# A change to a kernel

A Trainium2 kernel in Tile for eight cores. Each change is traced through the code before it is run; then its result is given, and at the end why.

## The inputs

From the reference program:

~~~python
D_MODEL = 1024
BATCH = 1
SEQ = 2048
DEPTH = 1
CHUNK = 64
Q_BLOCK = 128
HEAD_DIM = 64
D_MIX = D_MODEL
A_HEADS = 8
A_WIDTH = A_HEADS * HEAD_DIM
A_KV_DIM = HEAD_DIM
IDX_HEADS = 4
IDX_DIM = 64
TOPK_MAX = 256
B_HEADS = 8
B_KV_HEADS = 2
B_GROUP = B_HEADS // B_KV_HEADS
B_WIDTH = B_HEADS * HEAD_DIM
WINDOW = 128
WIN_CHUNKS = WINDOW // CHUNK
N_ALIBI = A_HEADS + B_HEADS
ALPHA = (2 * DEPTH) ** 0.25
BETA = (8 * DEPTH) ** -0.25
LN_EPS = 1e-5
SPLITS = (A_WIDTH, A_KV_DIM, A_KV_DIM, A_WIDTH, IDX_HEADS * IDX_DIM, IDX_DIM, IDX_HEADS,
          B_WIDTH, B_KV_HEADS * HEAD_DIM, B_KV_HEADS * HEAD_DIM, B_WIDTH)
IN_COLS = sum(SPLITS)
V_SLICES = (2, 9)
kernel_name = "hybrid_dsa_swa_sink_deepnorm"
_drawn_inputs = setup_float32
def setup_float32(seed: int = 0) -> dict:
    key = jax.random.key(0)
    k_x, k_in, k_out, k_sink, k_g, k_b = jax.random.split(key, 6)
    x = jax.random.normal(k_x, (BATCH, SEQ, D_MODEL), jnp.float32)
    col_scale = np.concatenate([np.full((s,), BETA if i in V_SLICES else 1.0, np.float32)
                                for i, s in enumerate(SPLITS)])
    w_in = (jax.random.normal(k_in, (DEPTH, D_MODEL, IN_COLS), jnp.float32)
            * (D_MODEL ** -0.5) * jnp.asarray(col_scale))
    w_out = jax.random.normal(k_out, (DEPTH, D_MIX, D_MODEL), jnp.float32) * (D_MIX ** -0.5) * BETA
    sinks = jax.random.normal(k_sink, (DEPTH, B_HEADS), jnp.float32) * 0.5
    ln_g = 1.0 + 0.02 * jax.random.normal(k_g, (DEPTH, D_MODEL), jnp.float32)
    ln_b = 0.02 * jax.random.normal(k_b, (DEPTH, D_MODEL), jnp.float32)
    return {"x": x, "w_in": w_in, "w_out": w_out, "sinks": sinks, "ln_g": ln_g, "ln_b": ln_b}
def setup_float32(seed=0):
    import zlib
    import numpy as np
    out = dict(_drawn_inputs(seed))
    spreads = {}
    factors = {}
    for name, (base, spread) in spreads.items():
        noise = np.random.default_rng([zlib.crc32(name.encode()), seed]).standard_normal(out[name].shape)
        drawn = base * np.exp(spread * noise) if base else spread * noise
        out[name] = __import__('jax').numpy.asarray(drawn.astype(out[name].dtype))
    for name, factor in factors.items():
        out[name] = (out[name] * factor).astype(out[name].dtype)
    return out
def setup_inputs():
    return {k: jnp.asarray(v).astype(jnp.bfloat16) for k, v in setup_float32(0).items()}
~~~

## The kernel

This version passes the check below. Parts that the changes do not touch are left out, as marked.

~~~python
import math
from statistics import NormalDist
import numpy as np
import ml_dtypes
import concourse.bass as bass
import concourse.tile as tile
from concourse import mybir
from concourse.kernels.custom_comms.mesh import tile_mesh_einops_device
from concourse.libnrt import PhysicalAddress, get_dma_mask_from_physical
from concourse.replica_groups import logical_to_physical_core_id
BF = mybir.dt.bfloat16
F32 = mybir.dt.float32
ACTF = mybir.ActivationFunctionType
ALU = mybir.AluOpType
AX = mybir.AxisListType
bf = ml_dtypes.bfloat16
GROUP = [list(range(8))]
NP = 8
PEN = 2.0 ** 60
CLIP = 0.75
DELTA = 4.0
EPSZ = 2.0 ** -100
SLOPES = np.array([2.0 ** (-8.0 * (i + 1) / 16) for i in range(16)], dtype=np.float32)
SLA, SLB = SLOPES[0::2], SLOPES[1::2]
ALPHA = float(2 ** 0.25)
NEG = -1e18
PIECES = [[(0, 512), (512, 1024)], [(0, 256), (256, 512), (512, 768), (768, 1024)]]
HO = [0, 2, 4, 6, 1, 3, 5, 7]
def input_shard_spec():
    return {}
def split3(v):
    h = v.astype(bf)
    m = (v - h.astype(np.float32)).astype(bf)
    l = (v - h.astype(np.float32) - m.astype(np.float32)).astype(bf)
    return h, m, l
def host_consts():
# ... lines 37 to 107 left out
    sm = np.tile(np.array([1, -1, 0, 1, 2, 3, 4, 5, 6, 7, 8], np.float32)[None], (128, 1))
# ... lines 109 to 112 left out
def kernel(tc, ins, outs):
    nc = tc.nc
    C = {k: nc.inline_tensor(v, name="cst_" + k) for k, v in host_consts().items()}
# ... lines 116 to 119 left out
    SYNC = mybir.DependencyInfo(mybir.DependencyClass.Sync, mybir.DependencyReason.DATA)
# ... lines 121 to 128 left out
    ):
        def psa():
            return PSA.tile([128, 512], F32, name="ps")
        def psl():
            return PSL.tile([128, 2, 512], F32, name="pl")
        def psbf():
            t = PSA.tile([128, 512], F32, name="ps")
            return t[:].bitcast(BF).rearrange("p (k c) -> p k c", k=8)
        wv = w_in.rearrange("(k p) c -> p k c", p=128)
        early = P.tile([128, 7168], BF, name="early")
        xk = early[:, 0:2048].rearrange("p (a d) -> p a d", a=2)
        def loadw(name, c0, n, o=None):
            if o is None:
                tl = P.tile([128, 8, n], BF, name=name)[:]
            else:
                tl = early[:, o:o + 8 * n].rearrange("p (k c) -> p k c", k=8)
            return tl, nc.sync.dma_start(out=tl, in_=wv[:, :, c0:c0 + n])
        ident = P.tile([128, 128], BF, name="ident")
# ... lines 147 to 151 left out
        xq = P.tile([128, 2, 1024], BF, name="xq")
# ... lines 153 to 156 left out
        e2 = P.tile([128, 8, 16], BF, name="e2")
        eb = P.tile([128, 64], BF, name="eb")
        qa = P.tile([128, 8, 256], BF, name="qa")
        R1 = P.tile([128, 8, 2, 256], BF, name="R1")
# ... lines 161 to 164 left out
        big = {0: P.tile([128, 4096], BF, name="big0"), 1: P.tile([128, 4096], BF, name="big1"),
               2: P.tile([128, 8192], BF, name="big2")}
        WOFF = {0: (0, 0), 1476: (1, 0), 640: (2, 0), 2244: (2, 4096)}
        bulk = []
        def loadbig(c0):
            u, o = WOFF[c0]
            v = big[u][:, o:o + 4096].rearrange("p (k c) -> p k c", k=8)
            bulk.append(nc.sync.dma_start(out=v, in_=wv[:, :, c0:c0 + 512]))
            return v
# ... lines 174 to 180 left out
        tq = P.tile([128, 2], F32, name="tq")
        bulk.append(nc.sync.dma_start(out=tq[:], in_=C["tq"][bass.ds(pid, 1), :, :].rearrange("o p c -> (o p) c")))
        ebl = P.tile([64, 128], F32, name="ebl")
        bulk.append(nc.sync.dma_start(out=ebl[:], in_=C["ebl"][bass.ds(pid, 1), :, :].rearrange("o p c -> (o p) c")))
        wo = P.tile([128, 8, 1024], BF, name="wo")
        bulk.append(nc.sync.dma_start(out=wo[:, 0:4, :], in_=w_out[0:512, :].rearrange("(k p) c -> p k c", p=128)))
        bulk.append(nc.sync.dma_start(out=wo[:, 4:8, :], in_=w_out[512:1024, :].rearrange("(k p) c -> p k c", p=128)))
        lg = P.tile([128, 1024], BF, name="lg")
        lb = P.tile([128, 1024], BF, name="lb")
        bulk.append(nc.sync.dma_start(out=lg[:], in_=ins["ln_g"][0:1, :].broadcast_to([128, 1024])))
        bulk.append(nc.sync.dma_start(out=lb[:], in_=ins["ln_b"][0:1, :].broadcast_to([128, 1024])))
        vis = P.tile([128, 16], F32, name="vis")
        nc.gpsimd.dma_start(out=vis[:], in_=C["vis"][:, :])
        tab = P.tile([128, 8, 2], F32, name="tab")
        nc.gpsimd.dma_start(out=tab[:], in_=C["tab"].rearrange("p (c t) -> p c t", t=2))
        sm = P.tile([128, 11], F32, name="sm")
        nc.gpsimd.dma_start(out=sm[:], in_=C["sm"][:, :])
        tsel = P.tile([128, 128], BF, name="tsel")
        nc.vector.memset(tsel[:], 0.0)
        nc.gpsimd.dma_start(out=tsel[0:18, :], in_=C["tsel"][:, :])
        tie = P.tile([128, 2048], BF, name="tie")
        nc.vector.memset(tie[:], 0.0)
        nc.gpsimd.dma_start(out=tie[0:18, :], in_=C["tie"][:, :])
        sk = P.tile([128, 4], BF, name="sk")
        for u in range(2):
            nc.gpsimd.dma_start(out=sk[64 * u:64 * u + 64, :], in_=ins["sinks"][0:1, u::2].broadcast_to([64, 4]))
        Z = P.tile([128, 2, 5], F32, name="Z")
        nc.gpsimd.memset(Z[:, :, 1:2], 0.0)
        skc = P.tile([128, 4], F32, name="skc")
        skn = P.tile([128, 4], F32, name="skn")
        onef = P.tile([128, 1], F32, name="onef")
# ... lines 212 to 215 left out
        for j in range(3):
            nc.gpsimd.tensor_tensor(skn[:, 0:1], skn[:, 0:1], skn[:, j + 1:j + 2], ALU.add)
        for t in range(2):
            nc.gpsimd.tensor_scalar(Z[:, t, 4:5], skn[:, 0:1], 4.0, None, ALU.add)
        warm = P.tile([128, 1], F32, name="warm")
        nc.gpsimd.memset(warm[:], 0.0)
        nc.scalar.activation(warm[:], warm[:], ACTF.Silu)
        fuel = P.tile([128, 512], BF, name="fuel")
        nc.vector.memset(fuel[:], 0.0)
        def keep_warm(n, ps, after=None):
            for i in range(n):
                m = nc.tensor.matmul(ps, lhsT=fuel[:, 0:128], rhs=fuel[:], start=True, stop=True)
                if i == 0 and after is not None:
                    tc.add_manual_dep(m.ins, after.ins.name, SYNC, reason="keeps the clock up")
        keep_warm(10, psa()[:])
        xkT = early[:, 2048:4096].rearrange("p (k c) -> p k c", k=8)
        xqT = P.tile([128, 8, 256], BF, name="xqT")
        def xpose(src, dst):
            for t in range(2):
                pt = psbf()
                for k in range(8):
                    nc.tensor.transpose(pt[:, k, :], src[:, t, 128 * k:128 * k + 128], ident[:])
                if t == 0:
                    nc.vector.tensor_copy(dst[:, :, 0:128], pt)
                else:
                    nc.vector.tensor_copy(dst[:, 0:4, 128:256], pt[:, 0:4, :])
                    nc.scalar.copy(dst[:, 4:8, 128:256], pt[:, 4:8, :])
        def projT(ps, lhs, rhs):
            for k in range(8):
                nc.tensor.matmul(ps, lhsT=lhs(k), rhs=rhs[:, k, :], start=(k == 0), stop=(k == 7))
        xpose(xk, xkT)
        S1 = P.tile([64, 2, 256], BF, name="S1")
# ... lines 248 to 251 left out
        S2 = P.tile([128, 648], BF, name="S2")
        R2 = P.tile([128, 8, 648], BF, name="R2")
        with tc.collective(replica_groups=GROUP, shared_outs=[R1[0:64]], sems=1) as cg:
# ... lines 255 to 260 left out
            qi = P.tile([128, 4, 256], BF, name="qi")
            nc.gpsimd.memset(qi[64:128], 0.0)
            wi = P.tile([128, 2, 4], F32, name="wi")
            dg = P.tile([128, 2, 4, 128], BF, name="dg")
            for t in (1, 0):
# ... lines 266 to 270 left out
                for h in range(4):
                    eng = nc.vector if t == 1 else nc.gpsimd
                    dgi = eng.tensor_scalar(dg[:, t, h, :], ident[:], wi[:, t, h:h + 1], None, ALU.mult)
                    if t == 1 and h == 0:
                        tc.add_manual_dep(first_bulk.ins, dgi.ins.name, SYNC, reason="behind the first exchange")
# ... lines 276 to 295 left out
        def exchange2():
            with tc.collective(replica_groups=GROUP, shared_outs=[R2[:]], sems=1) as cg:
                n2 = cg.remote_dma_broadcast_einops(R2[:], S2[:], remote_sem=cg.sems[0], repeat="R p f -> S p R f")
                cg.wait_inc(cg.sems[0], n2, acquire=[R2[:]])
        va3 = P.tile([128, 16, 192], BF, name="va3")
        nc.gpsimd.memset(va3[:, :, 64:128], 1.0)
        def spread_va():
            for a in range(2):
                for u in range(2):
                    nc.sync.dma_start(out=va3[:].rearrange("p (r a) d -> p a r d", a=2)[:, a, :, 128 * u:128 * u + 64],
                                      in_=R2[:, :, 256 + 196 * a:256 + 196 * a + 64])
        def va_blk(b, g):
            return va3[:, b, 64 * g:64 * g + 128]
        def vb_blk(c0, kv):
            o = 256 + 196 * (c0 % 2) + 65 + 64 * kv
            return R2[:, c0 // 2, o:o + 64]
        NK = [1024, 2048]
        Sc = [P.tile([128, NK[t]], F32, name="Sc%d" % t) for t in range(2)]
        bs = P.tile([128, 2, 2, 6], F32, name="bs")
        def score_dots(t, sc):
            R = W.tile([128, 4, 512], BF, name="R")
# ... lines 317 to 328 left out
        def score_sum(t, sc, R):
# ... lines 330 to 336 left out
            else:
                nc.vector.tensor_tensor(dst.rearrange("p (c s) -> p c s", s=64), ps[:].rearrange("p (c s) -> p c s", s=64),
                                        vis[:, 8 * sc:8 * sc + 8].unsqueeze(2).broadcast_to([128, 8, 64]), ALU.add)
            if sc <= t:
                nc.vector.bn_stats(bs[:, t, sc, :], ps[:])
        def proj_qa(po):
            for m in range(4):
                projT(po[:, m // 2, 256 * (m % 2):256 * (m % 2) + 256], lambda k: w_qa[:, k, 128 * m:128 * m + 128], xqT)
        def evict_qa(po, u, v, eng):
            eng(qa[0:64, 4 * u + 2 * v:4 * u + 2 * v + 2, :], po[64 * u:64 * u + 64, v].rearrange("p (b q) -> p b q", b=2), 0.125)
        qb = P.tile([128, 32, 2, 4, 8], BF, name="qb")
        nc.gpsimd.memset(qb[0:64, :, 1], 0.0)
        nc.gpsimd.memset(qb[64:128, :, 0], 0.0)
        def wide():
            return PSO.tile([128, 2, 512], F32, name="O")
        def proj_qb():
            po = wide()
            proj_heads(po, w_qb)
            return po
        def proj_heads(po, w):
            for m in range(4):
                projT(po[:, m // 2, 256 * (m % 2):256 * (m % 2) + 256], lambda k: w[:, k, 128 * m:128 * m + 128], xqT)
        def evict_qb(po, kv, u, eng):
            eng(qb[64 * kv:64 * kv + 64, :, kv, u::2, :].rearrange("p c m i -> p m c i"),
                po[64 * u:64 * u + 64, kv, :].rearrange("p (m c i) -> p m c i", m=2, i=8), 0.125)
        gA = P.tile([128, 4, 256], BF, name="gA")
        gB = P.tile([128, 4, 256], BF, name="gB")
        silus = []
        def silu(dst, po):
            silus.append(nc.scalar.activation(dst[:].rearrange("p a b -> p (a b)"), po[:].rearrange("p a b -> p (a b)"), ACTF.Silu))
        def cs(n):
            return n
        Pb = P.tile([128, 32, 64], BF, name="Pb")
        ones = P.tile([128, 64], BF, name="ones")
        nc.gpsimd.memset(ones[:], 1.0)
        vbS = P.tile([128, 16, 128], BF, name="vbS")
        def shift_vb():
            for a in range(2):
                o = 256 + 196 * a + 65
                nc.sync.dma_start(out=vbS[64:128].rearrange("p (r a) d -> p a r d", a=2)[:, a],
                                    in_=R2[0:64, :, o:o + 128])
            nc.gpsimd.memset(vbS[0:64, 0, :], 0.0)
            nc.sync.dma_start(out=vbS[0:64].rearrange("p (r a) d -> p a r d", a=2)[:, 1],
                                in_=R2[64:128, :, 256 + 65:256 + 65 + 128])
            nc.sync.dma_start(out=vbS[0:64].rearrange("p (r a) d -> p a r d", a=2)[:, 0, 1:8],
                                in_=R2[64:128, 0:7, 452 + 65:452 + 65 + 128])
        yB = P.tile([128, 32, 4, 8], BF, name="yB")
        es = P.tile([128, 4, 8], F32, name="es")
# ... lines 385 to 404 left out
        def window_exp(g, ps):
            pe_ = W.tile([128, 8, 64], BF, name="pe_")
            nc.scalar.activation(pe_[:].rearrange("p a b -> p (a b)"), ps[:], ACTF.Exp)
            return pe_
        def window_mult(g, pe_):
            nc.vector.tensor_tensor(Pb[:, 8 * g:8 * g + 8, :], pe_[:], eb[:].unsqueeze(1).broadcast_to([128, 8, 64]),
                                    ALU.mult)
            if g == 0:
                nc.vector.memset(Pb[0:64, 0, :], 0.0)
                nc.vector.tensor_tensor(Pb[64:128, 0, :], pe0[64:128, :], eb[64:128, :], ALU.mult)
        def window_first():
            ps0 = psl()[:, 0, :]
            nc.tensor.matmul(ps0[64:128, 0:64], lhsT=R2[:, 0, 0:64], rhs=qb[:, 0], start=True, stop=True)
            return ps0
        pe0 = P.tile([128, 64], BF, name="pe0")
        def window_first_exp(ps0):
            nc.scalar.activation(pe0[64:128, :], ps0[64:128, 0:64], ACTF.Exp)
        def window_sums(g, po, pl):
# ... lines 423 to 438 left out
            ls = W1.tile([128, 16, 4, 8], F32, name="ls")
            rc = W1.tile([128, 512], F32, name="rc")
            return po, pl, ls, rc
        wsum = [P.tile([128, 1], F32, name="wsum%d" % t) for t in range(2)]
        def window_ls(w, t):
            nc.vector.scalar_tensor_tensor(w[2][:].rearrange("p c j i -> p c (j i)"), w[1].rearrange("p (c s) -> p c s", c=16), 0.0,
                                           es[:].rearrange("p j i -> p (j i)").unsqueeze(1).broadcast_to([128, 16, 32]), ALU.add, ALU.add,
                                           accum_out=wsum[t][:])
            nc.gpsimd.tensor_scalar(Z[:, t, 3:4], wsum[t][:], 1e19, None, ALU.is_gt)
        def window_recip(w):
            rc = w[3]
            after_table(nc.scalar.activation(rc[:], w[2][:].rearrange("p c j i -> p (c j i)"), ACTF.Ln))
            nc.scalar.activation(rc[:], rc[:], ACTF.Exp, scale=-1.0)
        def window_out(g, w):
            tmp = W1.tile([128, 512], F32, name="tmp")
            nc.vector.scalar_tensor_tensor(tmp[:], w[0], 1.0 / ALPHA, w[3][:], ALU.mult, ALU.mult)
            nc.gpsimd.tensor_tensor(yB[:, 16 * g:16 * g + 16],
                                    tmp[:].rearrange("p (c j i) -> p c j i", j=4, i=8),
                                    gB[:, :, 128 * g:128 * g + 128].rearrange("p j (c i) -> p c j i", i=8), ALU.mult)
        PB = [P.tile([128, 7168], BF, name="early"), P.tile([128, 4096], BF, name="big0"),
              P.tile([128, 4096], BF, name="big1"), P.tile([128, 8192], BF, name="big2")]
        NQ = [[128 - 16 * max(0, b - 8 * t) for b in range(8 * t + 8)] for t in range(2)]
# ... lines 461 to 468 left out
        def Pv(t, b):
            u, o = off[t, b]
            return PB[u][:, o:o + 8 * NQ[t][b]].rearrange("p (h q) -> p h q", h=8)
        def attn_logits(t, b):
            nq = NQ[t][b]
            ps2 = psl()
            for g in range(2):
                lv = ps2[:, g, 0:4 * nq].rearrange("p (h q) -> p h q", h=4)
                nc.tensor.matmul(lv, lhsT=R1[:, b // 2, 1, 128 * (b % 2):128 * (b % 2) + 128],
                                 rhs=qa[:, 4 * g:4 * g + 4, 128 * t + 128 - nq:128 * t + 128], start=True, stop=True)
            return ps2
        def attn_exp(t, b, ps2):
            nq = NQ[t][b]
            nc.scalar.activation(Pv(t, b).rearrange("p (g h) q -> p g (h q)", g=2), ps2[:, :, 0:4 * nq], ACTF.Exp)
            if b >= 8 * t:
                nc.gpsimd.tensor_tensor(Pv(t, b)[:, :, 0:16], Pv(t, b)[:, :, 0:16], e2[:], ALU.mult)
        I32 = mybir.dt.int32
        junkd = P.tile([128, 1024], BF, name="junkd")
        junka = P.tile([128, 2048], BF, name="junka")
        zc = P.tile([128, 4], F32, name="zc")
# ... lines 489 to 491 left out
        V = nc.vector
        TT = V.tensor_tensor
        def st(name, shape, dt=F32):
            return P.tile([128] + shape, dt, name=name)[:]
        X = [st("X%d" % u, [2, 2]) for u in range(2)]
        PZ = st("PZ", [2, 2])
        LH, SB, HL = st("LH", [2, 2]), st("SB", [2, 2]), st("HL", [2, 2])
        E = st("E", [2, 2])
# ... lines 500 to 508 left out
        def count(x_):
            nc.scalar.activation(junka[:], Sc[1][:], ACTF.Sign, bias=x_[:, 0, 1:2], scale=-1.0, accum_out=cS)
            return V.tensor_scalar(junkd[:], Sc[0][:], x_[:, 0, 0:1], None, ALU.is_ge, ALU.add, accum_out=cA)
        def b2(m):
            return m.unsqueeze(1).broadcast_to([128, 2, 2])
        def search_stats():
# ... lines 515 to 518 left out
            V.tensor_scalar(sg.bitcast(I32), sg.bitcast(I32), 1, None, ALU.logical_shift_right)
            V.tensor_scalar(sg.bitcast(I32), sg.bitcast(I32), 0x1FBD1DF5, None, ALU.add)
            TT(lin, tab[:, 0:3, :], sg.unsqueeze(1).broadcast_to([128, 3, 2]), ALU.mult)
            TT(lin, lin, mv[:, :, 0].unsqueeze(1).broadcast_to([128, 3, 2]), ALU.add)
            x0, g1, g2 = st("x0", [2, 2]), st("g1", [2, 2]), st("g2", [2, 2])
            V.tensor_scalar(g1, lin[:, 1:3, :], 0.05, None, ALU.mult)
# ... lines 525 to 535 left out
        def count_act(dst, src, u, t):
            nc.scalar.activation(junka[:, 0:1024], src, ACTF.Sign, bias=(zc[:, 0:1], tab[:, 7, t:t + 1])[u], scale=-1.0, accum_out=dst)
        def zeros_b():
            count_act(cz[0], Sc[1][:, 0:1024], 0, 1)
            count_act(cz[1], Sc[1][:, 0:1024], 1, 1)
        def zeros_a():
            count_act(cz[4], Sc[0][:], 0, 0)
            count_act(cz[5], Sc[0][:], 1, 0)
        def zeros_last():
            count_act(cz[2], Sc[1][:, 1024:2048], 0, 1)
            V.tensor_scalar(junkd[:], Sc[1][:, 1024:2048], tab[:, 7, 1:2], None, ALU.is_ge, ALU.add, accum_out=cz[3])
        def zeros_early():
            for u, pt in enumerate((X[1], PZ)):
                V.scalar_tensor_tensor(pt[:, 1, 0:1], cz[4 + u], -0.5, tab[:, 6, 0:1], ALU.mult, ALU.add)
                V.scalar_tensor_tensor(pt[:, 1, 1:2], cz[u], -0.5, tab[:, 6, 1:2], ALU.mult, ALU.add)
        def search_init(lin, x0):
            V.scalar_tensor_tensor(PZ[:, 1, 1:2], cz[3], -512.0, PZ[:, 1, 1:2], ALU.add, ALU.add)
            V.scalar_tensor_tensor(X[1][:, 1, 1:2], cz[2], -0.5, X[1][:, 1, 1:2], ALU.mult, ALU.add)
            V.tensor_scalar(nm, PZ[:, 1, :], 0.0, None, ALU.is_le)
            V.tensor_scalar(pm, X[1][:, 1, :], 0.0, None, ALU.is_gt)
            V.copy_predicated(X[0][:, 0, :], nm, x0[:, 1, :])
            V.copy_predicated(X[0][:, 0, :], pm, x0[:, 0, :])
        def search_bracket(lin):
            V.copy_predicated(LH[:, 0, :], pm, X[1][:, 0, :])
            V.copy_predicated(LH[:, 1, :], pm, lin[:, 1, :])
            V.copy_predicated(LH[:, 0, :], nm, lin[:, 2, :])
            V.copy_predicated(LH[:, 1, :], nm, PZ[:, 0, :])
            V.copy_predicated(X[1], b2(nm), PZ)
            V.tensor_scalar(SB, LH, CLIP, None, ALU.mult)
        def remember(x_):
            TT(e_, x_[:, 1, :], x_[:, 1, :], ALU.mult)
            V.tensor_scalar(m3, e_, 16.0, None, ALU.is_le)
            V.copy_predicated(E, b2(m3), x_)
        def search_pass(it, bg):
            G = nc.gpsimd if it > 0 else V
            x_, xp = X[it % 2], X[(it + 1) % 2]
            f, fp = x_[:, 1, :], xp[:, 1, :]
            last = it == NP - 1
            S["count"] = count(x_)
            if it == 0:
                search_bracket(sst[0])
            else:
                if not last:
                    G.tensor_scalar(x75, xp[:, 0, :], CLIP, None, ALU.mult)
                    G.tensor_scalar(m2[:, 0, :], fp, 0.0, None, ALU.is_gt)
                    G.tensor_scalar(m2[:, 1, :], fp, 0.0, None, ALU.is_le)
                G.tensor_tensor(e_, fp, fp, ALU.mult)
                G.tensor_scalar(m3, e_, 16.0, None, ALU.is_le)
            if not last:
                G.tensor_tensor(t_, fp, tab[:, 4, :], ALU.subtract)
                G.tensor_tensor(w_, x_[:, 0, :], xp[:, 0, :], ALU.subtract)
                G.tensor_scalar(sg_, w_, 0.0, 2 * DELTA, ALU.is_gt, ALU.mult)
                G.tensor_tensor(kd, t_, sg_, ALU.add)
                G.tensor_scalar(x25, x_[:, 0, :], 1.0 - CLIP, None, ALU.mult)
                if it > 0:
                    V.copy_predicated(SB, m2, b2(x75))
                G.tensor_tensor(HL, SB, b2(x25), ALU.add)
            bg()
            if it > 0:
                V.copy_predicated(E, b2(m3), xp)
            def diff(t, raw, sc):
                c = slice(t, t + 1)
                if not last:
                    V.scalar_tensor_tensor(d_[t], raw, -sc, kd[:, c], ALU.mult, ALU.add)
                V.scalar_tensor_tensor(f[:, c], raw, sc, tab[:, 3, c], ALU.mult, ALU.add)
            def ratio(t):
                V.reciprocal(d_[t], d_[t])
                TT(p_[t], f[:, t:t + 1], w_[:, t:t + 1], ALU.mult)
            def step(t):
                V.scalar_tensor_tensor(p_[t], p_[t], d_[t], x_[:, 0, t:t + 1], ALU.mult, ALU.add)
            def clip(t):
                V.tensor_scalar(xp[:, 0, t:t + 1], p_[t], HL[:, 0, t:t + 1], HL[:, 1, t:t + 1], ALU.max, ALU.min)
            diff(0, cA, 1.0)
            if last:
                diff(1, cS, -0.5)
                remember(x_)
            else:
                ratio(0)
                diff(1, cS, -0.5)
                step(0)
                ratio(1)
                step(1)
                clip(1)
                clip(0)
        sel = [P.tile([128, NK[t]], BF, name="sel%d" % t) for t in range(2)]
        mT = [junka[:, 0:1024].rearrange("p (b q) -> p b q", b=8), tie[:].rearrange("p (b q) -> p b q", b=16)]
        Wt = [P.tile([128, NK[t]], F32, name="Wt%d" % t) for t in range(2)]
        cat = P.tile([128, 2, 9], F32, name="cat")
        nE = st("nE", [2])
        c16 = P.tile([128, 16], F32, name="c16")
        def pen(h):
            sl = slice(1024 * h, 1024 * h + 1024)
            nc.scalar.activation(Wt[1][:, sl], Sc[1][:, sl], ACTF.Relu, bias=nE[:, 1:2], scale=PEN)
        jj, sb = st("jj", [2]), st("sb", [2])
        def search_check():
            nc.gpsimd.tensor_scalar(jj, E[:, 1, :], -1.0, 4.25, ALU.mult, ALU.add)
            nc.gpsimd.tensor_scalar(jj, jj, 12582912.0, -12582912.0, ALU.add, ALU.add)
            nc.gpsimd.tensor_tensor(sb, E[:, 1, :], E[:, 1, :], ALU.mult)
            nc.gpsimd.tensor_scalar(sb, sb, 16.0, None, ALU.is_gt)
            nc.gpsimd.tensor_tensor(sb, sb, tab[:, 5, :], ALU.mult)
            nc.gpsimd.tensor_scalar(Z[:, :, 2], sb, 0.0, 1.0, ALU.max, ALU.min)
        def extract_T(t):
            V.tensor_copy(cat[:, t, 0:1], E[:, 0, t:t + 1])
            T, o9 = st("T%d" % t, [1]), st("o9%d" % t, [9])
            V.scalar_tensor_tensor(o9, sm[:, 2:11], jj[:, t:t + 1], cat[:, t, :], ALU.is_equal, ALU.mult, accum_out=T)
            TT(T, T, tab[:, 5, t:t + 1], ALU.min)
            for u in range(t + 1):
                sl = slice(1024 * u, 1024 * u + 1024)
                V.tensor_scalar(sel[t][:, sl], Sc[t][:, sl], T, None, ALU.is_lt)
        def mask_T(t, ps, u=0):
            pv = ps.bitcast(BF).rearrange("p (k c) -> p k c", c=128)
            for b in range(8):
                nc.tensor.transpose(pv[:, b, :], sel[t][:, 1024 * u + 128 * b:1024 * u + 128 * b + 128], ident[:])
            return pv
        def mask_out(t, pv, u):
            sl = slice(8 * u, 8 * u + 8)
            V.tensor_scalar(mT[t][:, sl, :], pv, -1.0, 1.0, ALU.mult, ALU.add)
        def attn_mult(t, b, eng=V):
            nq = NQ[t][b]
            eng.tensor_tensor(Pv(t, b), Pv(t, b), mT[t][:, b, 128 - nq:128].unsqueeze(1).broadcast_to([128, 8, nq]), ALU.mult)
        def attn_pv(t, O, b, start, stop):
            nq = NQ[t][b]
            for g in range(2):
                nc.tensor.matmul(O[g].rearrange("p (h q) -> p h q", h=4)[:, :, 128 - nq:128], lhsT=va_blk(b, g),
                                 rhs=Pv(t, b)[:, 4 * g:4 * g + 4, :], start=start, stop=stop, skip_group_check=True)
        every = [[[nc.dram_tensor("every%d%d%d" % (e, t, u), [16, 7, 8, c1 - c0], BF) for u, (c0, c1) in enumerate(PIECES[1 - e])]
                  for t in range(2)] for e in range(2)]
        SEM = [[0, 4], [9, 11]]
        lnl = [Wt[0][:, 512 * t:512 * t + 512] for t in range(2)]
        def normalise(t, O):
            tmp = W1.tile([128, 512], F32, name="tmp")
            ri = W1.tile([128, 512], F32, name="rc")
            yT = W1.tile([128, 4, 128], BF, name="yT")
            rows = [slice(0, 64), slice(64, 128)]
            def log(g):
                after_table(nc.scalar.activation(lnl[t][rows[g], :], O[g][rows[1 - g], :], ACTF.Ln, bias=zc[rows[1 - g], 2:3]))
            def gate(g):
                a = rows[g]
                V.scalar_tensor_tensor(tmp[a, :].rearrange("p (k q) -> p k q", k=4), O[g][a, :].rearrange("p (k q) -> p k q", k=4),
                                       1.0 / ALPHA, gA[a, :, 128 * t:128 * t + 128], ALU.mult, ALU.mult)
            log(0)
            if t == 0:
                gate(1)
                log(1)
                gate(0)
            else:
                log(1)
                gate(0)
                gate(1)
            for u in range(2):
                sl = slice(256 * u, 256 * u + 256)
                nc.scalar.activation(ri[:, sl], lnl[t][:, sl], ACTF.Exp, scale=-1.0)
                TT(yT[:, 2 * u:2 * u + 2, :].rearrange("p k q -> p (k q)"), tmp[:, sl], ri[:, sl], ALU.mult)
            return yT
        def check_sums(t):
            lc = W1.tile([128, 16, 4, 8], F32, name="ls")[:].rearrange("p a b c -> p (a b c)")
            (V if t else nc.gpsimd).tensor_scalar(lc, lnl[t], -69.0, 69.0, ALU.max, ALU.min)
            V.scalar_tensor_tensor(junkd[:, 0:512], lnl[t], 0.0, lc, ALU.add, ALU.not_equal, accum_out=Z[:, t, 0:1])
        bad = P.tile([16, 4], F32, name="bad")
        bads = P.tile([16, 8, 4], F32, name="bads")
        flag = P.tile([16, 1], I32, name="flag")
        ones16 = P.tile([128, 16], F32, name="ones16")
        nc.gpsimd.memset(ones16[:], 1.0)
        nc.gpsimd.memset(bad[:], 0.0)
        def share_flag(ps, cc):
            nc.tensor.matmul(ps, lhsT=ones16[:], rhs=Z[:].rearrange("p t c -> p (t c)"), start=True, stop=True, skip_group_check=True)
            V.reduce_max(bad[:, 0:1], ps, axis=AX.X)
            return cc.remote_dma_broadcast_einops(bads[:], bad[:], remote_sem=cc.sems[8], repeat="R p f -> S p R f")
        def any_flag(n, cc):
            cc.wait_inc(cc.sems[8], n, acquire=[bads[:]])
            V.reduce_max(flag[:], bads[:].rearrange("p r c -> p (r c)"), axis=AX.X)
            return nc.values_load(flag[0:1, 0:1], engines=[ENG.PE, ENG.DVE, ENG.Activation, ENG.Pool])
        def recompute(t, po, Op, S_):
            nk, nb, fl = NK[t], NK[t] // 128, "p a b -> p (a b)"
            V.tensor_copy(Wt[t][:], Sc[t][:])
            for _ in range(32):
                V.max(c16[:, 0:8], Wt[t][:])
                V.match_replace(out=Wt[t][:], in_to_replace=c16[:, 0:8], in_values=Wt[t][:], imm_value=-3e38)
            V.tensor_scalar(sel[t][:], Wt[t][:], -1e38, None, ALU.is_gt)
            V.scalar_tensor_tensor(sel[t][:], Sc[t][:], -1e17, sel[t][:], ALU.is_lt, ALU.max)
            skb, skf = W1.tile([64, 1], BF, name="skb"), W1.tile([64, 1], F32, name="skf")
            for hh in range(8):
                nc.gpsimd.dma_start(out=skb[8 * hh:8 * hh + 8, :], in_=ins["sinks"][0:1, hh:hh + 1].broadcast_to([8, 1]))
            V.tensor_copy(skf[:], skb[:])
            Lw = Wt[1][0:64, 0:512].rearrange("p (c s) -> p c s", c=4)
            Pw = PB[0][0:64, 0:512].rearrange("p (c s) -> p c s", c=4)
            mw, lw, ew = (W1.tile([64, 4], F32, name=n) for n in ("mw", "lw", "ew"))
            tr_ = S_[:, 1, :].bitcast(BF).rearrange("p (k c) -> p k c", c=64)
            def b4(v):
                return v[:].unsqueeze(2).broadcast_to([64, 4, 128])
            for n0 in range(16 * t, 16 * t + 16, 4):
                for u in range(4):
                    n = n0 + u
                    k0 = 64 * (n - 1)
                    for hf in range(2):
                        kk = max(k0 + 64 * hf, 0)
                        nc.tensor.matmul(S_[0:64, 0, 128 * u + 64 * hf:128 * u + 64 * hf + 64],
                                         lhsT=qb[:, n].rearrange("p a b c -> p (a b c)"),
                                         rhs=R2[:, kk // 256, kk % 256:kk % 256 + 64], start=True, stop=True,
                                         skip_group_check=True)
                TT(Lw, S_[0:64, 0, :].rearrange("p (c s) -> p c s", c=4), ebl[:].unsqueeze(1).broadcast_to([64, 4, 128]), ALU.add)
                if n0 == 0:
                    V.memset(Lw[:, 0, 0:64], -1e30)
                V.reduce_max(mw[:], Lw, axis=AX.X)
                V.tensor_scalar(mw[:], mw[:], skf[:], None, ALU.max)
                TT(Lw, Lw, b4(mw), ALU.subtract)
                nc.scalar.activation(Lw, Lw, ACTF.Exp)
                nc.scalar.activation(ew[:], mw[:], ACTF.Exp, bias=skf[:], scale=-1.0)
                V.reduce_sum(lw[:], Lw, axis=AX.X)
                TT(lw[:], lw[:], ew[:], ALU.add)
                V.reciprocal(lw[:], lw[:])
                TT(Pw, Lw, b4(lw), ALU.mult)
                for u in range(4):
                    nc.tensor.transpose(tr_[:, u, :], Pw[:, u, :], ident[0:64, 0:64])
                V.tensor_copy(Pb[:, n0:n0 + 4, :], tr_[:, 0:4, :])
            window_sums(t, S_[:, 0, :], S_[:, 1, :])
            for j in range(4):
                V.scalar_tensor_tensor(yBT[t][:, j, :].rearrange("p (c i) -> p c i", i=8),
                                       S_[:, 0, :].rearrange("p (c j i) -> p c j i", j=4, i=8)[:, :, j, :], 1.0 / ALPHA,
                                       gB[:, j, 128 * t:128 * t + 128].rearrange("p (c i) -> p c i", i=8), ALU.mult, ALU.mult)
            out_first(t, po)
            D = Wt[0][:] if t == 0 else Sc[1][:]
            L = Wt[1][:, 0:nk]
            nc.gpsimd.dma_start(out=D, in_=C["pos"][0:1, 0:nk].broadcast_to([128, nk]))
            V.tensor_scalar(D, D, tq[:, t:t + 1], None, ALU.subtract)
            V.scalar_tensor_tensor(D, D, -1.0, D, ALU.mult, ALU.max)
            Pn = PB[0][:, 0:nk]
            PT = PB[0][:, 2048:2048 + nk].rearrange("p (b q) -> p b q", q=128)
            yg = W1.tile([128, 512], BF, name="yg")
            mx, l1 = W1.tile([128, 1], F32, name="mx"), W1.tile([128, 1], F32, name="l1")
            for h in range(8):
                for u in range(t + 1):
                    sl = slice(1024 * u, 1024 * u + 1024)
                    for v in range(2):
                        nc.tensor.matmul(S_[:, v, :], lhsT=qa[0:64, HO.index(h), 128 * t:128 * t + 128],
                                         rhs=R1[0:64, 4 * u + 2 * v:4 * u + 2 * v + 2, 1, :], start=True, stop=True)
                    V.scalar_tensor_tensor(L[:, sl], D[:, sl], -float(SLA[h]), S_[:].rearrange(fl), ALU.mult, ALU.add)
                V.scalar_tensor_tensor(L, sel[t][:], -1e30, L, ALU.mult, ALU.add)
                V.reduce_max(mx[:], L, axis=AX.X)
                V.tensor_scalar(mx[:], mx[:], -1.0, None, ALU.mult)
                nc.scalar.activation(Pn, L, ACTF.Exp, bias=mx[:], accum_out=l1[:])
                trs = S_[:].rearrange(fl).bitcast(BF).rearrange("p (k c) -> p k c", c=128)
                for b in range(nb):
                    nc.tensor.transpose(trs[:, b, :], Pn[:, 128 * b:128 * b + 128], ident[:])
                V.tensor_copy(PT, trs[:, 0:nb, :])
                oh_ = Op[:, 64 * h:64 * h + 64]
                for b in range(nb):
                    nc.tensor.matmul(oh_, lhsT=PT[:, b, :], rhs=va3[:, b, 0:64], start=(b == 0), stop=(b == nb - 1),
                                     skip_group_check=True)
                V.reciprocal(l1[:], l1[:])
                V.tensor_scalar(yg[:, 64 * h:64 * h + 64], oh_, l1[:], None, ALU.mult)
            yT = W1.tile([128, 4, 128], BF, name="yT")
            for k in range(4):
                nc.tensor.transpose(trs[:, k, :], yg[:, 128 * k:128 * k + 128], ident[:])
            V.scalar_tensor_tensor(yT[:], trs[:, 0:4, :], 1.0 / ALPHA, gA[:, :, 128 * t:128 * t + 128], ALU.mult, ALU.mult)
            out_second(po, yT)
        def first_parts(t, po):
            for n2 in range(2):
                sl = slice(512 * n2, 512 * n2 + 512)
                nc.tensor.matmul(po[n2], lhsT=ident[:], rhs=xq[:, t, sl], start=True, stop=False)
                yield
                for k in range(4):
                    nc.tensor.matmul(po[n2], lhsT=yBT[t][:, k, :], rhs=wo[:, 4 + k, sl], start=False, stop=False)
                    yield
        def take(parts, n):
            for _ in range(n):
                next(parts, None)
        def out_first(t, po):
            for n2 in range(2):
                sl = slice(512 * n2, 512 * n2 + 512)
                nc.tensor.matmul(po[n2], lhsT=ident[:], rhs=xq[:, t, sl], start=True, stop=False)
                for k in range(4):
                    nc.tensor.matmul(po[n2], lhsT=yBT[t][:, k, :], rhs=wo[:, 4 + k, sl], start=False, stop=False)
        def out_second(po, yT, halves=(0, 1), ks=range(4)):
            for n2 in halves:
                for k in ks:
                    nc.tensor.matmul(po[n2], lhsT=yT[:, k, :], rhs=wo[:, k, 512 * n2:512 * n2 + 512], start=False, stop=(k == 3))
        def layer_norm(t, po, cols=PIECES[1]):
            yo = []
            for _ in norm_steps(po, cols, yo):
                pass
            return yo
        def norm_steps(po, cols, yo, acols=None):
            sd = W.tile([128, 2, 6], F32, name="sd")
            V.bn_stats(sd[:, 0, :], po[0])
            yield
            V.bn_stats(sd[:, 1, :], po[1])
            yield
            mv = W.tile([128, 2], F32, name="mv")
            V.bn_aggr(mv[:], sd[:])
            rs, ng, nm = (W.tile([128, 1], F32, name=n) for n in ("rs", "ng", "nm"))
            V.tensor_scalar(ng[:], mv[:, 0:1], -1.0, None, ALU.mult)
            after_table(nc.scalar.activation(rs[:], mv[:, 1:2], ACTF.Ln, bias=zc[:, 3:4]))
            nc.scalar.activation(rs[:], rs[:], ACTF.Exp, scale=-0.5)
            nc.scalar.activation(nm[:], ng[:], ACTF.Identity, scale=rs[:])
            yn = [W1.tile([128, 512], BF, name="yn%d" % u) for u in range(2)]
            yh = [W.tile([128, 512], BF, name="yo%d" % u) for u in range(2)]
            parts = [(c0 // 512, slice(c0 % 512, c0 % 512 + c1 - c0), slice(c0, c1)) for c0, c1 in cols]
            yield
            for c0, c1 in acols or cols:
                n2, h = c0 // 512, slice(c0 % 512, c0 % 512 + c1 - c0)
                nc.scalar.activation(yn[n2][:, h], po[n2][:, h], ACTF.Identity, bias=nm[:], scale=rs[:])
            for n2, h, sl in parts:
                yield
                TT(yn[n2][:, h], yn[n2][:, h], lg[:, sl], ALU.mult)
                TT(yh[n2][:, h], yn[n2][:, h], lb[:, sl], ALU.add)
                yo.append(yh[n2][:, h])
        def ship(t, yo, cc, again=None):
            for arm in tc.SwitchCoreId([mybir.EngineType.Pool] + ([mybir.EngineType.SP] if again is None else []), n=512):
                if again is None:
                    send(t, yo, cc, arm, 0)
                else:
                    with tc.If(again > 0):
                        for v in range(2):
                            send(v, [yo[v][:, c0:c1] for c0, c1 in PIECES[0]], cc, arm, 1)
        def send(t, yo, cc, arm, e):
            q = nc.gpsimd if e else nc.sync
            cols, ev, s0 = PIECES[1 - e], every[e][t], SEM[e][t]
            rank = arm.logical % 8
            base = arm.logical - rank
            phys = [logical_to_physical_core_id(base + p, arm.node_id_4) for p in range(8)]
            masks = [get_dma_mask_from_physical(phys[p], phys[0]) for p in range(8)]
            if rank == 0:
                if t == 0 and e == 0:
                    cc.wait_entry_barrier(synchronizes=[p[:, :, :, :] for x_ in every for ee in x_ for p in ee])
                n = len(cols)
                for u in range(n + 2):
                    if u >= 2:
                        (c0, c1), e_ = cols[u - 2], ev[u - 2]
                        cc.wait_inc(cc.sems[s0 + u - 2], sum(m.bit_count() for m in masks[1:]), acquire=[e_[:, :, :, :]])
                        q.dma_start(out=oh[t, :, 8:64, c0:c1], in_=e_.rearrange("c r i d -> c (r i) d"))
                    if u < n:
                        q.dma_start(out=ov[t, :, :, 0, cols[u][0]:cols[u][1]], in_=yo[u])
            else:
                to = PhysicalAddress.from_phys(phys[0], node_id=arm.node_id_4)
                for u in range(len(cols)):
                    cc.remote_dma(ev[u][:, rank - 1, :, :], yo[u], remote_sem=cc.sems[s0 + u], pid=to.pnc,
                                  routing_id=to.rid, dma_engine_mask=masks[rank])
        yBT = [P.tile([128, 4, 128], BF, name="yBT%d" % t) for t in range(2)]
        def wfin(t):
            nc.gpsimd.tensor_copy(yBT[t][:].rearrange("p j (c i) -> p j c i", i=8),
                                  yB[:, 16 * t:16 * t + 16].rearrange("p c j i -> p j c i"))
        ENG = mybir.EngineType
        NOSYNC = mybir.DependencyInfo(mybir.DependencyClass.NoSync, mybir.DependencyReason.DATA)
        table = []
        def load_table():
            p = nc.scalar.preload_act_table_set("natural_log_exp_and_others")
            for i in silus:
                tc.add_manual_dep(p.ins, i.ins.name, NOSYNC, reason="tables")
            table.append(p)
        def after_table(i):
            tc.add_manual_dep(i.ins, table[0].ins.name, NOSYNC, reason="tables")
        with tc.manual_schedule(engines={ENG.PE, ENG.DVE, ENG.Activation}):
            order = [(1, 0), (1, 1), (0, 0), (0, 1), (1, 2), (1, 3)]
            Rs, L, S, WL = {}, {}, {}, {}
            for n, (t, sc) in enumerate(order):
                Rs[n], f = score_dots(t, sc)
                if n == 0:
                    for d in bulk:
                        tc.add_manual_dep(d.ins, f.ins.name, SYNC, reason="bulk loads behind the first exchange")
# ... lines 896 to 917 left out
            def end_filler():
                ww = wide()
                S["po"] = [ww[:, 0, :], ww[:, 1, :]]
                S["of"] = first_parts(0, S["po"])
                take(S["of"], 3)
            def before(it):
                if it == 2:
                    WL[0] = window_logits(0)
                    WL[1] = window_logits(1)
                    WL["f"] = window_first()
                elif it == 3:
                    S["qa"] = psl()
                    proj_qa(S["qa"])
            mul, mulv = nc.scalar.mul, V.tensor_scalar_mul
            PW = {}
            def acts(it):
                if it == 0:
                    evict_qb(S["q"], 1, 0, mul)
                    evict_qb(S["q"], 1, 1, mul)
                elif it == 1:
                    evict_qb(S["q"], 0, 0, mul)
                    evict_qb(S["q"], 0, 1, mul)
                elif it == 2:
                    silu(gB, gb_)
                elif it == 3:
                    silu(gA, ga_)
                    load_table()
                elif it == 4:
                    PW[0] = window_exp(0, WL[0])
                    WL[2] = window_logits(2)
                    window_first_exp(WL["f"])
                    PW[1] = window_exp(1, WL[1])
                    WL[3] = window_logits(3)
                elif it == 5:
                    PW[2] = window_exp(2, WL[2])
                    PW[3] = window_exp(3, WL[3])
                    after_table(nc.scalar.activation(es[:], skc[:].unsqueeze(2).broadcast_to([128, 4, 8]), ACTF.Exp))
                    ww = wide()
                    S["w"] = window_sums(0, ww[:, 0, :], ww[:, 1, :])
                    S["kw"] = psl()[:, 0, :]
                    keep_warm(6, S["kw"])
                elif it == 6:
                    keep_warm(7, S["kw"], S["count"])
                    evict_qa(S["qa"], 0, 0, mul)
                    window_recip(S["w"])
                elif it == 7:
                    keep_warm(7, S["kw"], S["count"])
                    evict_qa(S["qa"], 0, 1, mul)
                    evict_qa(S["qa"], 1, 0, mul)
                    evict_qa(S["qa"], 1, 1, mul)
                    S["w1"] = window_sums(1, psa()[:], psa()[:])
                    L[0] = attn_logits(0, 0)
                    L[1] = attn_logits(0, 1)
                    end_filler()
            def dves(it):
                if it == 5:
                    window_mult(0, PW[0])
                    window_mult(1, PW[1])
                elif it == 6:
                    window_ls(S["w"], 0)
                elif it == 7:
                    window_out(0, S["w"])
                    wfin(0)
                    window_mult(2, PW[2])
                    window_mult(3, PW[3])
            for it in range(NP):
                before(it)
                search_pass(it, lambda: dves(it))
                acts(it)
            V.tensor_scalar(nE, E[:, 0, :], -PEN, None, ALU.mult)
            V.tensor_scalar(Wt[0][:], Sc[0][:], E[:, 0, 0:1], -1e30, ALU.is_ge, ALU.mult)
            pen(1)
            pen(0)
            search_check()
            TT(Wt[0][:], Sc[0][:], Wt[0][:], ALU.add)
            for h in (1, 0):
                sl = slice(1024 * h, 1024 * h + 1024)
                nc.gpsimd.tensor_tensor(Wt[1][:, sl], Sc[1][:, sl], Wt[1][:, sl], ALU.subtract)
            V.max(cat[:, 0, 1:9], Wt[0][:])
            seq = [(0, b) for b in range(8)] + [(1, b) for b in range(16)]
            lg_, ex_ = [2], [0]
            def next_exp(n, ahead=True):
                for _ in range(n):
                    attn_exp(*seq[ex_[0]], L.pop(ex_[0]))
                    ex_[0] += 1
                    if ahead:
                        next_logits()
            def next_logits():
                if lg_[0] < len(seq):
                    L[lg_[0]] = attn_logits(*seq[lg_[0]])
                    lg_[0] += 1
            extract_T(0)
            for n in range(6):
                next_exp(1)
                if n == 0:
                    window_ls(S["w1"], 1)
                if n == 3:
                    window_recip(S["w1"])
                if n < 3:
                    take(S["of"], 1)
                if n >= 2:
                    keep_warm(2, S["w1"][1])
            next_exp(2)
            V.max(c16[:, 8:16], Wt[1][:, 1024:2048])
            V.max(c16[:, 0:8], Wt[1][:, 0:1024])
            window_out(1, S["w1"])
            wfin(1)
            V.max(cat[:, 1, 1:9], c16[:])
            extract_T(1)
            mk0 = mask_T(0, psa()[:])
            next_exp(1)
            mk1 = mask_T(1, psa()[:], 0)
            mask_out(0, mk0, 0)
            mask_out(1, mk1, 0)
            next_exp(1)
            mk1 = mask_T(1, psa()[:], 1)
            attn_mult(0, 0)
            attn_mult(0, 1)
            mask_out(1, mk1, 1)
            O = [psa()[:], psa()[:]]
            for b in range(2, 8):
                attn_mult(0, b)
            def pv_a(b0, b1):
                for b in range(b0, b1):
                    attn_pv(0, O, b, b == 0, b == 7)
            next_exp(1)
            pv_a(0, 1)
            next_exp(1)
            pv_a(1, 3)
            next_exp(1)
            pv_a(3, 8)
            attn_mult(1, 0)
            attn_mult(1, 1)
            next_exp(1)
            POOL = {2, 5}
            with tc.collective(replica_groups=GROUP, shared_outs=[e[:, :, :, :] for x_ in every for ee in x_ for e in ee] + [bads[:]], sems=13) as cc:
                yT = normalise(0, O)
                take(S["of"], 9)
                O = [psa()[:], psa()[:]]
                yo = []
                steps = norm_steps(S["po"], PIECES[1], yo, PIECES[0])
                for b in range(2, 16):
                    attn_mult(1, b, nc.gpsimd if b in POOL else V)
                    if b == 2:
                        attn_pv(1, O, 0, True, False)
                    attn_pv(1, O, b - 1, False, False)
                    if b in (3, 4):
                        out_second(S["po"], yT, (b - 3,))
                    if ex_[0] < 24:
                        next_exp(1)
                    if b == 8:
                        next(steps)
                    if b in (8, 9, 12):
                        next(steps)
                    if b == 10:
                        check_sums(0)
                po = [psl()[:, 0, :], psl()[:, 0, :]]
                of = first_parts(1, po)
                take(of, 3)
                for _ in steps:
                    pass
                ship(0, yo, cc)
                attn_pv(1, O, 15, False, True)
                take(of, 9)
                yT = normalise(1, O)
                tr = wide()
                out_second(po, yT, (0,))
                check_sums(1)
                yo = []
                steps = norm_steps(po, PIECES[1], yo)
                next(steps)
                out_second(po, yT, (1,), range(2))
                nf = share_flag(tr[0:16, 1, 0:10], cc)
                out_second(po, yT, (1,), range(2, 4))
                for _ in range(3):
                    next(steps)
                again = any_flag(nf, cc)
                for _ in steps:
                    pass
                ship(1, yo, cc)
                yo2 = [PB[1][:, 1024 * t:1024 * t + 1024] for t in range(2)]
                with tc.If(again > 0):
                    Op, S_ = psa(), wide()
                    for t in range(2):
                        po = [psl()[:, 0, :], psl()[:, 0, :]]
                        recompute(t, po, Op[:], S_)
                        for y, (c0, c1) in zip(layer_norm(t, po), PIECES[1]):
                            V.tensor_copy(yo2[t][:, c0:c1], y)
                ship(2, yo2, cc, again)
~~~

## The check

Each version is built for the chip and then run in the instruction-level simulator with its race detector on. The run must end, and the outputs must be finite and agree with the reference within bounds. A version can fail by a data race, a semaphore race, a deadlock, NaN or inf, wrong values, a read of memory that it has not written, or a refusal by the build. The simulator fills memory that was never written with NaN and refuses most reads of bytes that still belong to an earlier tile. Tile gives a tile its slot at its first write; tiles of one tag take their slots in the order in which the code first writes them, while other ready work may be reordered; a deadlock over slots is found when the kernel is built.

## Change 1, to the kernel above

~~~diff
--- before.py
+++ after.py
@@ -703,7 +703,10 @@
             return cc.remote_dma_broadcast_einops(bads[:], bad[:], remote_sem=cc.sems[8], repeat="R p f -> S p R f")
         def any_flag(n, cc):
             cc.wait_inc(cc.sems[8], n, acquire=[bads[:]])
-            V.reduce_max(flag[:], bads[:].rearrange("p r c -> p (r c)"), axis=AX.X)
+            for n in (4, 2):
+                nc.gpsimd.tensor_tensor(bads[:, 0:n, 0], bads[:, 0:n, 0], bads[:, n:2 * n, 0], ALU.add)
+            nc.gpsimd.tensor_tensor(flag[:], bads[:, 0:1, 0], bads[:, 1:2, 0], ALU.add)
+        def load_flag():
             return nc.values_load(flag[0:1, 0:1], engines=[ENG.PE, ENG.DVE, ENG.Activation, ENG.Pool])
         def recompute(t, po, Op, S_):
             nk, nb, fl = NK[t], NK[t] // 128, "p a b -> p (a b)"
@@ -1091,9 +1094,10 @@
                 out_second(po, yT, (1,), range(2, 4))
                 for _ in range(3):
                     next(steps)
-                again = any_flag(nf, cc)
+                any_flag(nf, cc)
                 for _ in steps:
                     pass
+                again = load_flag()
                 ship(1, yo, cc)
                 yo2 = [PB[1][:, 1024 * t:1024 * t + 1024] for t in range(2)]
                 with tc.If(again > 0):
~~~

### Trace

1. The diff, hunk by hunk.
 - Hunk 1, `any_flag`: the single `V.reduce_max(flag[:], bads...)` becomes two in-place Pool adds on column 0 of `bads` [16, 8, 4] F32 and a third Pool add into `flag` [16, 1] I32. The `return nc.values_load(...)` moves into a new `load_flag`.
 - Hunk 2, call site: `any_flag(nf, cc)` keeps its place, and `again = load_flag()` now follows the rest of `steps`, before `ship(1, yo, cc)`. No pool tag, PSUM bank, semaphore number or allocation changes.

2. Loop by hand. Trip n=4: out and in0 are `bads[:, 0:4, 0]`, in1 is `bads[:, 4:8, 0]`, each [16, 4] with a step of 4 floats. Trip n=2: `bads[:, 0:2, 0]` plus `bads[:, 2:4, 0]`, each [16, 2]. Last: `bads[:, 0:1, 0]` plus `bads[:, 1:2, 0]` into `flag[:]`, all [16, 1]. Ranks 0 to 7 each enter once: slot 0 holds 0+4+2+6, and slot 1 holds 1+5+3+7. The output overlaps in0 only exactly, never in1. The indices close.

3. Does the loop variable `n` spoil the wait count? `cc.wait_inc(cc.sems[8], n, acquire=[bads[:]])` is evaluated before `for n in (4, 2):`, so the wait receives the real count. Nothing reads `n` later. Closed.

4. Are the bytes written before the first read? `nc.gpsimd.memset(bad[:], 0.0)` fills all of `bad`, and `V.reduce_max(bad[:, 0:1], ps, ...)` fills column 0. The broadcast `"R p f -> S p R f"` delivers each rank's [16, 4] into its slot of `bads`, and the wait acquires the whole buffer. All eight column-0 cells have landed. Columns 1 to 3 are zero and can be dropped.

5. Is a sum equal in meaning to the maximum? Cancellation would need negative cells. `Z[:, :, 1:2]` is memset to zero, `ones16` sums it to zero, and `share_flag` takes the maximum over ten columns including it, so each finite cell is at least 0. The sum is positive exactly when some cell is positive. On a clean run every cell is 0.0, and `flag` becomes 0. A fractional cell can only be rounded from a larger number than before, and `tc.If(again > 0)` tests only the sign. Every core sums the same eight values in the same order, so cores agree on the branch.

6. Operand legality: `bads` and `flag` are P tiles in SBUF, so Pool reads no PSUM; `ps` is still reduced on DVE. Inputs are F32 and the output I32. The Trainium skill's GPSIMD page says the ordinary elementwise path computes in fp32 and reserves the exact integer path for all-integer operands; it does not spell out the output conversion. A clean 0.0 has the bit pattern of integer 0 either way, so the tested value does not hinge on it. The adds are elementwise, not an accumulation.

7. Do consecutive Pool adds see each other's writes? The GPSIMD page warns that a Pool instruction may read stale bytes that a different core wrote just before. All rows are partitions 0 to 15, owned by core 0, and elementwise work stays there. The tile dependencies on `bads` also order add 1, add 2 and add 3, since Tile tracks read-after-write.

8. New local writes to a shared out: can a remote write land after add 1? `bads` is broadcast into once, by `share_flag`, and the wait covers that broadcast's count. No later line sends into `bads`; `ship` targets only `every`. Rank slots of other cores are not touched, because the adds are local. The acquire orders the remote writes before the adds. Ordering closes here.

9. Could Pool now wait in a cycle? Add 1 waits for all eight flags. A core sends its flag after `check_sums(1)` and the matmul on `Z`, all before `any_flag` and independent of any `ship(1)`. `ship(0)` is ahead on Pool; rank 0's waits there need the other cores' `ship(0)` sends, which also precede their `any_flag`. No core needs another core's `ship(1)` to raise its flag. The chain runs one way.

10. The moved load: remaining `steps` work is the `TT` pairs on `yn`, `yh`, `lg`, `lb`, none touching `flag`. After that, `values_load` on PE, DVE, Activation and Pool reads `flag` behind Pool's third add through the tile dependency. `ship(1, yo, cc)` is called with `again=None`; the first use is `tc.If(again > 0)`, after the assignment. `yo` is full by then as before. The same four engines hold the value for the conditional.

11. Weighing: the riskiest new access is the in-place Pool write to `bads`, closed by `cc.wait_inc(cc.sems[8], n, acquire=[bads[:]])` together with the single broadcast. Values, indices, ordering and waits all close; the remaining doubt is a builder objection to a locally written shared out or the mixed dtype, which no printed line shows. The forecast is a pass.

Verdict before the run: it passes the check (chance of passing: 84 in 100).

### Result

The version was refused by the build.

~~~text
AssertionError: tensor_tensor on nc.gpsimd: an integer add needs in0, in1 and out of one dtype, got dt.float32, dt.float32 and dt.int32 (neuron-cc: NCC_EBIR028 "Integer TensorTensor operation add requires matching dtypes for all operands"); convert first, or use nc.vector.tensor_tensor
~~~

## Trying a fix

Step 6 met this line and let the dtypes pass, so it did not find the fault. The message refuses an integer add on nc.gpsimd whose in0, in1 and out differ in dtype. Its first two names, dt.float32 and dt.float32, are the slices bads[:, 0:1, 0] and bads[:, 1:2, 0] of the F32 tile bads; dt.int32 is out, the I32 tile flag. The two loop trips are F32 throughout and are not at fault. The old V.reduce_max also went from F32 to I32, but it was no Pool add; the change brought in the mixed add. A repair on Pool can finish the sum in one dtype and convert it separately, since values_load reads flag. Adding trip 1 to the loop leaves the total in slot 0, and a Pool copy converts it. Moving the last add to V would put the eight-core wait back on DVE, ahead of the remaining norm steps. No other printed Pool add mixes F32 with I32.

~~~diff
--- before.py
+++ after.py
@@ -704,7 +704,7 @@
         def any_flag(n, cc):
             cc.wait_inc(cc.sems[8], n, acquire=[bads[:]])
-            for n in (4, 2):
+            for n in (4, 2, 1):
                 nc.gpsimd.tensor_tensor(bads[:, 0:n, 0], bads[:, 0:n, 0], bads[:, n:2 * n, 0], ALU.add)
-            nc.gpsimd.tensor_tensor(flag[:], bads[:, 0:1, 0], bads[:, 1:2, 0], ALU.add)
+            nc.gpsimd.tensor_copy(flag[:], bads[:, 0:1, 0])
         def load_flag():
             return nc.values_load(flag[0:1, 0:1], engines=[ENG.PE, ENG.DVE, ENG.Activation, ENG.Pool])
~~~

All three adds are now F32 in and out, and only the copy changes dtype, so the refused form is gone. The third trip writes slot 0 and reads slots 0 and 1, both landed. A clean sum of 0.0 converts to integer 0. New risk is a refusal of a converting copy on Pool; a second fault hidden so far could be the local writes to the shared out bads. Both look unlikely, so a pass is expected. Chance of passing: 86 in 100.

The patched version passed the check.

The pass confirms that float32 adds with one converting Pool copy build, and that the local writes to `bads` and the moved load hold in the simulator; the patched version was not run on a chip. It cures the fault for the check, keeps the reduction on Pool and gives up only the fusion of the last add with the conversion. The two hunks were not tested apart, and the rejected move to `V` was not tried.

## Why change 1 failed

The rule comes from the build's message: an integer add in a Pool `tensor_tensor`, here one whose out is dt.int32, needs in0, in1 and out of one dtype. The Trainium skill's GPSIMD page fits it, since it ties the exact integer add to inputs and output of a single 32-bit integer dtype. Before the change, `V.reduce_max` did the reduction and the conversion on the Vector engine, where the Pool rule does not apply.

On a chip. The build refuses this version, so no program exists and nothing reaches a chip.

The trace in hindsight. Step 6 went wrong. It set down the deciding fact, "Inputs are F32 and the output I32", and then put it aside with "the tested value does not hinge on it". It weighed only the numerical result and never showed that a Pool add may mix these dtypes. The declarations of `bads` and `flag`, beside the page's condition of one dtype for all operands, were reason to doubt it. Step 11 named "the mixed dtype" as a doubt but gave it little weight because "no printed line shows" an objection.

Step 9 also reads too much into `cc.wait_inc`: by default it executes nothing, so Pool on rank 0 does not stop at those waits in `ship(0)`; later accesses of the acquired buffers carry the wait. Its conclusion of no cycle agrees with the patched version, which ran to its end.

To carry over. When a reduction that also converts dtype is moved from the Vector engine to a Pool `tensor_tensor` add with an int32 output, check that in0, in1 and out share one dtype; otherwise add in float32 and convert with a separate copy.
